# A change to a kernel

A Trainium2 kernel in Tile. Each change is traced through the code before it is run; then its result is given, and at the end why.

## The inputs

From the reference program:

~~~python
D_MODEL = 1024
BATCH = 1
SEQ = 256
DEPTH = 2
CHUNK = 64
Q_BLOCK = 128
ROPE_BASE = 10000.0
LN_EPS = 1e-5
NEG = -1e30
RET_HEADS = 4
RET_DIM = 64
RET_W = RET_HEADS * RET_DIM
MLA_HEADS = 8
MLA_NOPE = 64
MLA_ROPE = 32
MLA_V = 64
MLA_Q_RANK = 256
MLA_KV_RANK = 128
MLA_W = MLA_HEADS * MLA_V
MLSTM_HEADS = 4
MLSTM_DIM = 64
MLSTM_W = MLSTM_HEADS * MLSTM_DIM
MLSTM_CONV = 4
MIX_W = RET_W + MLA_W + MLSTM_W
IN_SIZES = (RET_W, RET_W, RET_W, RET_W, MLA_Q_RANK, MLA_KV_RANK, MLA_ROPE, MLSTM_W, MLSTM_W, MLSTM_W, MLSTM_W, MLSTM_HEADS, MLSTM_HEADS)
IN_IS_VALUE = (False, False, True, False, False, False, False, False, False, True, False, False, False)
D_IN = sum(IN_SIZES)
D_FF = 2816
N_EXPERTS = 8
TOP_K = 2
D_FF_EXPERT = 3584
N_DENSE = (DEPTH + 1) // 2
N_MOE = DEPTH // 2
DN_ALPHA = (2 * DEPTH) ** 0.25
DN_BETA = (8 * DEPTH) ** -0.25
kernel_name = 'hybrid_retention_mla_mlstm_moe_block'
~~~

The reference program's inputs, by name, type and shape:

~~~text
x: float32 [1, 256, 1024]
w_in: float32 [2, 1024, 2472]
ret_gn_w: float32 [2, 256]
mla_q_norm_w: float32 [2, 256]
mla_w_uq: float32 [2, 256, 768]
mla_kv_norm_w: float32 [2, 128]
mla_w_ukv: float32 [2, 128, 1024]
mlstm_conv_w: float32 [2, 4, 512]
mlstm_conv_b: float32 [2, 512]
mlstm_b_i: float32 [2, 4]
mlstm_b_f: float32 [2, 4]
mlstm_gn_w: float32 [2, 256]
w_out: float32 [2, 1024, 1024]
ln1_w: float32 [2, 1024]
ln1_b: float32 [2, 1024]
ffn_w_gate: float32 [1, 1024, 2816]
ffn_w_up: float32 [1, 1024, 2816]
ffn_w_down: float32 [1, 2816, 1024]
moe_router: float32 [1, 1024, 8]
moe_w_gate: float32 [1, 8, 1024, 3584]
moe_w_up: float32 [1, 8, 1024, 3584]
moe_w_down: float32 [1, 8, 3584, 1024]
ln2_w: float32 [2, 1024]
ln2_b: float32 [2, 1024]
~~~

## The kernel

This version passes the check below. Parts that the changes do not touch are left out, as marked.

~~~python
import math
from contextlib import ExitStack
import numpy as np
import concourse.bass as bass
import concourse.tile as tile
from concourse import mybir
from concourse.bass import ds
from concourse._compat import with_exitstack
F32 = mybir.dt.float32
F32R = mybir.dt.float32r
BF16 = mybir.dt.bfloat16
I32 = mybir.dt.int32
AF = mybir.ActivationFunctionType
OP = mybir.AluOpType
AX = mybir.AxisListType
P = 128
S = 256
D = 1024
KT = D // P
# ... lines 20 to 31 left out
MHL, MHM = 6, 4
# ... lines 33 to 38 left out
BEHF = 1
FINE = 8
BEHR = 0
KEEP = {2, 4, 6, 7, 8, 10, 11, 12, 13, 14, 19, 25, 26, 27, 29, 31, 33, 36, 38, 40, 44, 46, 54, 56, 59, 61, 63, 64, 67, 69, 74, 75, 78, 84, 85, 86, 87, 88, 90, 97, 101, 103, 106, 108, 110, 112, 113, 115, 116, 117, 119, 122, 123, 124, 125, 129, 131, 132, 135, 137, 139, 142, 144, 146, 147, 149, 150, 152, 157, 159, 162, 165, 169, 171, 173, 175, 177, 178, 179, 182, 183, 185, 187}
BEHL = ((0, 0), (0, 1), (1, 0))
WR = (20, 55, 90)
XPOOL = ((0, 0), (0, 1), (1, 1))
RSH = (0, 1)
RXS = (1,)
CF = 0
WF = 0
WM = 5
WARM_NS = 60
W0 = 25
W00 = 60
LT = 1
LX = 11
W1 = 0
FDN = 7
WHERE = [None] * 4 + ["e1r"] * 5 + ["wp"] * (MHL - MHM) + ["eb"] * NEB
# ... lines 59 to 64 stand in the diff
NS = D_FE // 512
ORDER = [(0, 4), (1, 5), (2, 6), (3, 7)]
UNITS = [(e, s) for pair in ORDER for s in range(NS) for e in pair]
LATS = [{
        "ln": 25450, "conv": 10850, "lf": 4300, "scan": 1800, "soft": 5750, "copy": 1150, "dw": 3950, "cw": 150,
        "norm": 7150, "cell": 14450, "center": 7150, "turned": 400, "top": 3550, "latent": 6600, "gif": 400,
        "latent_free": 10500, "turn_free": 1000, "c": 650, "ur_free": 1700, "pcl_free": 0, "u": 50,
        "conv_free": 5800, "mqk": 8650, "v_free": 1050, "v": 1700, "up_free": 0, "qk": 2950, "vm_free": 100,
        "vm": 250, "pt_free": 1250, "att_free": 4750, "att": 0, "cell_free": 650, "rot_free": 850, "rqk": 3700,
        "rv_free": 0, "rv": 1200, "ret_free": 14450, "ln_skip": 300, "p_latent": 0, "p_conv": 11, "p_rot": 9,
        "p_out": 9, "p_proj": 12, "p_gates": 2, "p_up": 2, "p_att": 10, "p_cell": 2, "p_cell_out": 8, "p_ret": 2,
        "p_ret_out": 9},
    {
        "ln": 106150, "conv": 2250, "lf": 3800, "scan": 12000, "soft": 4500, "copy": 1750, "dw": 2650, "cw": 5500,
        "norm": 7300, "cell": 22500, "center": 3150, "turned": 1450, "top": 2300, "latent": 5950, "gif": 650,
        "latent_free": 10400, "turn_free": 500, "c": 1450, "ur_free": 450, "pcl_free": 0, "u": 0,
        "conv_free": 6950, "mqk": 300, "v_free": 450, "v": 1400, "up_free": 2750, "qk": 2600, "vm_free": 1100,
        "vm": 1600, "pt_free": 1000, "att_free": 3250, "att": 500, "cell_free": 1150, "rot_free": 300, "rqk": 4700,
        "rv_free": 0, "rv": 1200, "ret_free": 140450, "ln_skip": 2000, "p_latent": 5, "p_conv": 3, "p_rot": 6,
        "p_out": 2, "p_proj": 12, "p_gates": 5, "p_up": 7, "p_att": 1, "p_cell": 9, "p_cell_out": 4, "p_ret": 2,
        "p_ret_out": 0}]
def host_constants():
# ... lines 87 to 104 left out
    for h in range(RH):
        g = math.log(1.0 - 2.0 ** (-5.0 - h))
        d = np.where(diff >= 0, np.exp(np.maximum(diff, 0) * g) * 0.125, 0.0).astype(f32)
        dec.append(d)
# ... lines 109 to 125 left out
    for k in KEPT + EARLY + [k for k in c if k not in KEPT + EARLY + LATE] + LATE:
        off[k] = (o, c[k].shape[1])
        o += c[k].shape[1]
        cols.append(c[k].astype(f32))
# ... lines 130 to 143 left out
        self.time = None
    def fire(self, drv, dt):
        self.time = drv.t + dt
class Driver:
# ... lines 148 to 158 left out
    def add(self, prio, gen):
        self.n += 1
        self.chains.append([prio, self.n, gen, W(), self.t])
    def free(self, dt):
        self.released.append(self.t + dt)
    def ready(self, c):
        w = c[3]
        r = c[4] + w.dt
        for e in w.ev:
            if e.time is None:
# ... lines 169 to 177 left out
    def run(self):
        while self.chains:
            when = [(self.ready(c), c) for c in self.chains]
            now = [c for r, c in when if r <= self.t]
            if not now:
                self.t = min(r for r, _ in when)
# ... lines 184 to 189 left out
            try:
                c[3] = next(c[2])
# ... lines 192 to 194 left out
class Feed:
    def __init__(self):
        self.pieces, self.there, self.places, self.ahead = [], [], {}, AHEAD
        self.halves, self.done, self.behind, self.conv, self.free = [], 0, [], CONV, 0
    def add(self, *pieces, place=None):
        self.pieces += [(f, place) for f in pieces]
    def load(self, n):
        while n > 0 and self.pieces:
            f, place = self.pieces[0]
            if place is not None and place not in self.places:
                return
            self.pieces.pop(0)
            piece = Piece(self, f(*([self.places[place]] if place else [])))
            self.there.append(piece)
            n -= 1
    def next(self):
        self.load(self.ahead + 1 - len(self.there))
        return self.there.pop(0)
    def split(self, n):
        while self.done < min(n, len(self.halves)):
# ... lines 215 to 219 left out
class Piece:
    def __init__(self, feed, make):
        self.feed, self.make, self.out, self.n = feed, make, [None, None], len(feed.halves)
        feed.halves += [(self, 0), (self, 1)]
    def __getitem__(self, i):
        self.feed.split(self.n + i + 1 + self.feed.conv)
        return self.out[i]
@with_exitstack
def tile_hybrid_block(
    ctx: ExitStack, tc: tile.TileContext,
    x, x_t, w_in, mla_w_uq, mla_w_ukv, small, vecs, w_out, ln1_w, ln1_b, ffn_wg, ffn_wu, ffn_wd,
    router, moe_wg, moe_wu, moe_wd, ln2_w, ln2_b, cst, out, stop=None, dbg=None,
):
    nc = tc.nc
    pe, act, dve, pool, sp = nc.tensor, nc.scalar, nc.vector, nc.gpsimd, nc.sync
    def enter(*a, **k):
        return ctx.enter_context(tc.tile_pool(*a, **k))
    def gap(pl, n, tag):
        pl.tile([P, n // 4], F32, tag=tag, bufs=1, name=tag)
    ring = enter(name="ring", bufs=NRING)
    whl = enter(name="whl", bufs=MHL)
    bigp = enter(name="bigp", bufs=4)
# ... lines 242 to 245 left out
    def big(shape, dtype=F32R):
        return bigp.tile([P] + shape, dtype, tag="big", name="big")
# ... lines 248 to 257 left out
    def piece(src, a, b, by_col=False, pair=None, raw=None, cut=None, fine=False):
# ... lines 259 to 268 left out
        elif cut is None:
            sp.dma_start(wv, src)
        else:
            sp.dma_start(wv[:, :a // 2], src[:, :a // 2])
            cut.append(lambda: sp.dma_start(wv[:, a // 2:], src[:, a // 2:]))
        def half(i):
# ... lines 275 to 281 left out
            with ExitStack() as st:
                for i_ in feed.behind if feed.done > feed.free else ():
                    st.enter_context(tc.issue_after(i_))
                if feed.done - 1 in KEEP:
                    st.enter_context(tc.issue_after(next(j for j in reversed(nc.cur_bb.bb.instructions) if j.engine == dve.engine)))
                for c in ([(slice(None), j) for j in range(a_)] if a_ > 1 else [(slice(None), slice(None), slice(j * 512, j * 512 + 512)) for j in range(2)]) if fine else [slice(None)]:
                    act.copy(hv[c], src_[c])
# ... lines 289 to 294 left out
    def next_pair(moe=False):
        if moe and len(pairs) > MHM:
            routes["spare"] = ["wp%d" % i for i in pairs[MHM:]]
            del pairs[MHM:]
        pairs.append(pairs.pop(0))
# ... lines 300 to 304 left out
    feed = Feed()
    cuts = []
    def mm3(ps, s, m, first, last):
        pe.matmul(ps, s[0], m[0], start=first, stop=False)
        pe.matmul(ps, s[0], m[1], start=False, stop=False)
        pe.matmul(ps, s[1], m[0], start=False, stop=last)
    def mm3r(ps, s, m, first, last):
        pe.matmul(ps, s[0], m[0], start=first, stop=False)
        pe.matmul(ps, s[1], m[0], start=False, stop=False)
        pe.matmul(ps, s[0], m[1], start=False, stop=last)
    def split_from_psum(hi, lo, ps):
        act.copy(hi, ps)
        dve.tensor_tensor(lo, ps, hi.bitcast(F32), op=OP.subtract)
    def warm(n, of=None):
        pz = bank()
        of = ident.bitcast(BF16) if of is None else of
        for _ in range(n):
# ... lines 322 to 325 left out
    def transposed_x(xT, t):
        for half in range(2):
            pt = bank()
            for j in range(4):
                k = half * 4 + j
                pe.transpose(pt[:, j * P:(j + 1) * P], x_sb[:, t, k * P:(k + 1) * P], ident)
            v = pt.rearrange("p (j n) -> p j n", j=4)
            split_from_psum(xT[0][:, half * 4:half * 4 + 4, t * P:(t + 1) * P],
                            xT[1][:, half * 4:half * 4 + 4, t * P:(t + 1) * P], v)
    def rstd_of(mp, dst, var, n, more=None):
        v = mp.tile([P, n], F32, tag="rs_v", bufs=3, name="rs_v")
        t_ = mp.tile([P, n], F32, tag="rs_t", bufs=3, name="rs_t")
        if more is None:
# ... lines 339 to 343 left out
        for _ in range(3):
# ... lines 345 to 371 left out
    def norm_shift(t, rs, lb, src=None, done=None):
        src = x_sb[:, t] if src is None else src
# ... lines 374 to 378 left out
    def bcast_row(mp, src, n, tag, bufs=1):
# ... lines 380 to 383 left out
    def new_xT(part):
        xTs[part] = [big([KT, S]) for _ in range(2)]
        return xTs[part]
    def turn_x(part):
        def f(t):
            if t == 0:
                new_xT(part)
            transposed_x(xTs[part], t)
        return f
    def mixer_weights(l):
# ... lines 394 to 397 left out
        def by_channel(c0):
            return [lambda: piece(win[:, :, c0:c0 + 256], KT, 256)]
        feed.add(*by_token(0, 424, cuts if l == 0 else None), *by_channel(424), *by_channel(680), *by_token(936, 512), *by_channel(1448),
                 *by_channel(1704), *by_token(1960, 512))
        feed.add(*[lambda k0=k0: piece(wo[:, k0:k0 + 2], 2, D, pair=pair_in_one) for k0 in (2, 4)])
        feed.add(*[lambda k0=k0: piece(wo[:, k0:k0 + 2], 2, D) for k0 in (6, 0)])
# ... lines 404 to 412 left out
    def mixer(l, mq, ml, tabs, then):
        LAT = LATS[l]
        drv = Driver()
        early = ExitStack()
        mp = early.enter_context(phase("m%da" % l))
# ... lines 418 to 420 left out
        qT, kT = [big([MH, S], F32)[:96] for _ in range(2)]
# ... lines 422 to 428 left out
        def m3(ps, s, m, first, last):
            mm(ps, s[0], m[0], first, False)
            mm(ps, s[0], m[1], False, False)
            mm(ps, s[1], m[0], False, last)
        def m3r(ps, s, m, first, last):
            mm(ps, s[0], m[0], first, False)
            mm(ps, s[1], m[0], False, False)
            mm(ps, s[0], m[1], False, last)
        def take(name="pm"):
            drv.taken += 1
            return bank(name)
# ... lines 440 to 476 left out
        if l == 0:
            xv2 = x_t.rearrange("(k p) n -> p k n", p=P)
            xr = ring.tile([P, PIECE], F32, tag="w", name="xr").rearrange("p (k n) -> p k n", k=KT)
            for j in range(4):
                hs_ = slice(2 * j, 2 * j + 2)
                sp.dma_start(xr[:, hs_], xv2[:, hs_])
                act.copy(xT[0][:, hs_], xr[:, hs_])
                dve.tensor_tensor(xT[1][:, hs_], xr[:, hs_], xT[0][:, hs_].bitcast(F32), op=OP.subtract)
                if j % 2 == 0:
                    feed.load(1)
                else:
                    cuts.pop()()
# ... lines 489 to 492 left out
        if l == 0:
            feed.load(1)
            cme, pc, rows = mixer_tables(0, mp, ml)
            sp.dma_start(ck, cst[:, :_NKEPT])
        for n in range(2):
            feed.load(1)
# ... lines 499 to 506 left out
        def next_piece():
            used[0] += 1
            for f in hooks.pop(used[0], []):
                f()
            return feed.next()
        def token_group(n, together, done):
            yield W(banks=2)
            outs = [take() for _ in range(2)]
            pcs = []
            order = [(t, k) for k in range(KT) for t in range(2)] if together else [(t, k) for t in range(2) for k in range(KT)]
            for t, k in order:
                if k // 4 >= len(pcs):
                    pcs.append(next_piece())
# ... lines 520 to 524 left out
                m3(outs[t][:, :n], xs(k, t), (p_[0][:, k % 2], p_[1][:, k % 2]), k == 0, k == KT - 1)
                if k == KT - 1:
                    done(t, outs[t])
                yield W()
        def channel_group(done):
            yield W(banks=1)
            pcs = next_piece()
            ps = take()
            for k in range(KT):
                for j in range(2):
                    p_ = pcs[k // 4]
                    m3r(ps[:, j * S:(j + 1) * S], [q[:, k % 4, j * P:(j + 1) * P] for q in p_],
                        (xT[0][:, k], xT[1][:, k]), k == 0 and j == 0, k == KT - 1 and j == 1)
                if k == KT - 1:
# ... lines 539 to 545 left out
        def latent(t, ps):
# ... lines 547 to 550 left out
            act.activation(sq, ps[:, :256], AF.Square, scale=1.0 / 16, accum_out=ss[:, 0:1])
            act.activation(sq[:, :128], ps[:, 256:384], AF.Square, scale=128 ** -0.5, accum_out=ss[:, 1:2])
            rs = ml.tile([P, 2], F32, tag="ssr", bufs=2, name="ssr")
            rstd_of(ml, rs, ss, 2)
            if (l, t) in BEHL:
                feed.behind = [nc.cur_bb.bb.instructions[-1]]
# ... lines 557 to 572 left out
            pt = take()
            for j in range(4):
                tr(pt[:, j * P:(j + 1) * P], cn[:, j * P:(j + 1) * P], ident)
            tsl = slice(t * P, (t + 1) * P)
            for j in range(2):
                act.mul(cqT[:, j, tsl], pt[:, j * P:(j + 1) * P], pc[:, 20 + j:21 + j])
            act.mul(ckT[:, tsl], pt[:, 256:384], pc[:, 22:23])
            dve.tensor_copy(kT[64:, :, tsl], pt[64:96, None, 384:512].to_broadcast([32, MH, P]))
# ... lines 581 to 585 left out
        def gates():
# ... lines 587 to 590 left out
            act.activation(lf, lf, AF.Exp, scale=-1.0)
# ... lines 592 to 594 left out
            pu = take()
            mm(pu[:4, :S], lf[:, 0], ntri, True, False)
            mm(pu[:4, P:S], lf[:, 1], ntri[:, :P], False, False)
            mm(pu[:4, :P], gif[:, 0, 0], ident, False, False)
            mm(pu[:4, P:S], gif[:, 1, 0], ident, False, True)
            ur = ml.tile([4, S], F32, tag="t1", bufs=T1, name="ur")
            mr = ml.tile([4, S], F32, tag="t1", bufs=T1, name="mr")
            dve.tensor_copy(ur, pu[:4, :S])
            dve.tensor_copy(nselr, C("nsel"))
            dve.tensor_tensor_scan(mr, ur, ur, -3.0e38, op0=OP.max, op1=OP.max)
            act.copy(mrs[:4, :S], mr)
            dve.tensor_tensor(mrs[32:36, :S], mr, mrs[:4, :S].bitcast(F32), op=OP.subtract)
            act.copy(mrs[:4, S:], mrs[:4, P:S].bitcast(F32))
            act.copy(mrs[32:36, S:], mrs[32:36, P:S].bitcast(F32))
            drv.free(LAT["ur_free"])
            yield W(dt=LAT["scan"], banks=1)
            pcl = take()
# ... lines 612 to 620 left out
            pv = pcl[:, :16].rearrange("p (t g h) -> p t g h", t=2, g=2)
            dve.tensor_copy(uc, pv[:, :, 0])
            act.activation(emt, pv[:, :, 1], AF.Exp)
# ... lines 624 to 627 left out
        def conv_done(g):
            def done(ps):
                drv.add(LAT["p_conv"], conv(g, ps))
            return done
        def conv(g, ps):
            y = mp.tile([P, 2, S], F32, tag="t2", bufs=T2, name="y")
            th = mp.tile([P, 2, S], F32, tag="t2", bufs=T2, name="th")
            for j in range(2):
                c = 2 * g + j
                src = ps[:, j * S:(j + 1) * S]
                act.activation(y[:, j], src, AF.Identity, scale=pc[:, 12 + c:13 + c], bias=pc[:, 16 + c:17 + c])
# ... lines 639 to 645 left out
            yield W(dt=LAT["conv"])
            act.activation(th, y, AF.Tanh, scale=0.5)
# ... lines 648 to 656 left out
        def cell_values_done(t, ps):
            act.copy(vaug[:, t, :, :64], ps[:, :256].rearrange("p (h e) -> p h e", h=4))
            act.activation(og[:, t], ps[:, 256:], AF.Tanh, scale=0.5)
# ... lines 660 to 663 left out
        def up():
            yield W(ev=ev_c, banks=2)
            prs = []
            for j in range(2):
                pr = take()
# ... lines 669 to 671 left out
                act.copy(raw, pr[:, :S])
                prs.append((pr, raw))
                yield W()
            for j in range(2):
                yield W(banks=1)
                pn = take()
# ... lines 678 to 681 left out
                for r in range(2):
                    act.copy(qT[:64, 4 * j + r:4 * j + r + 3:2], pn[64 * r:64 * r + 64].rearrange("p (i n) -> p i n", i=2))
                drv.free(LAT["up_free"])
                yield W(banks=1)
                pk = take()
# ... lines 687 to 701 left out
            for t in range(2):
                yield W(banks=1)
                pvm = take()
                mm(pvm, ckT[:, t * P:(t + 1) * P], ukv[:, 512:], True, True)
                act.copy(vm[:, t], pvm)
# ... lines 707 to 709 left out
        ev_att = [Ev() for _ in range(6)]
        scale = 96 ** -0.5
        units = [(0, 0), (0, 1), (1, 0), (1, 1), (1, 2), (1, 3)]
        def attention():
            while units:
                t, g = units.pop(0)
# ... lines 716 to 719 left out
                ps = take()
# ... lines 721 to 727 left out
                dve.tensor_scalar(mx[:, :nh], mx[:, :nh], -scale, None, op0=OP.mult)
# ... lines 729 to 731 left out
                for i in range(nh):
                    act.activation(prv[:, i], pv3[:, i], AF.Exp, scale=scale, bias=mx[:, i:i + 1], accum_out=sm[:, i:i + 1])
# ... lines 734 to 740 left out
                act.copy(pT, ps)
                yield W(dt=LAT["copy"], ev=[ev_vm])
# ... lines 743 to 750 left out
                split_from_psum(aT[0][:, k0:k0 + n2, t * P:(t + 1) * P], aT[1][:, k0:k0 + n2, t * P:(t + 1) * P],
# ... lines 752 to 757 left out
        def merged(src, dst, t, ev):
            pt = take()
            for j in range(2):
                tr(pt[:, j * P:(j + 1) * P], src[:, j * P:(j + 1) * P], ident)
            if t == 0:
                dst["all"] = mq.tile([P, 2, 2, 2, P], F32R, tag=dst["tag"], name="mT")
            dst[t] = [dst["all"][:, t, i] for i in range(2)]
            split_from_psum(dst[t][0], dst[t][1], pt[:, :256].rearrange("p (j n) -> p j n", j=2))
            drv.free(LAT["att_free"])
            ev.fire(drv, LAT["att"])
        def norm(src, wgts, dst, evs, lat):
# ... lines 769 to 777 left out
            for t in range(2):
# ... lines 779 to 784 left out
                os_.append(of)
# ... lines 786 to 791 left out
        ev_dw = [Ev() for _ in range(4)]
        def cell():
            while heads:
                h = heads.pop(0)
                j = h // 2
                yield W(banks=1, ev=[ev_u])
                ps = take()
# ... lines 799 to 815 left out
        def cell_out():
            yield W(banks=2, ev=ev_dw + [ev_v])
            pss = [take() for _ in range(2)]
# ... lines 819 to 831 left out
            for _ in range(2):
# ... lines 833 to 843 left out
        def rotation(g, ps):
            raw = mp.tile([P, 2, S], F32, tag="t2", bufs=T2, name="rraw")
            act.copy(raw, ps.rearrange("p (j n) -> p j n", j=2))
            yield W(dt=LAT["copy"])
# ... lines 848 to 859 left out
        def retention_values_done(t, ps):
            act.copy(rv[:, t], ps[:, :256])
            act.activation(rg[:, t], ps[:, 256:], AF.Tanh, scale=0.5)
# ... lines 863 to 868 left out
        ev_ar = [Ev() for _ in range(4)]
        def retain():
            while rheads:
                h = rheads.pop(0)
                yield W(banks=1, ev=ev_rqk)
                ps = take()
# ... lines 875 to 884 left out
        def retain_out():
            yield W(banks=1, ev=ev_ar + [ev_rv])
            ps = take()
            pv = ps.rearrange("p (t h e) -> p t h e", t=2, h=4)
            for h in range(4):
                hs = slice(h * 64, (h + 1) * 64)
                weigh(lambda t: pv[:, t, h], ars[h], rv[:, 0, hs], rv[:, 1, hs])
            drv.free(LAT["ret_free"])
            ev_ret[0].fire(drv, 0)
            yield from norm(lambda t, h: pv[:, t, h], [rg[:, 0], rg[:, 1]], rT, ev_rT, LAT["norm"])
# ... lines 895 to 905 left out
        def output(t):
            if t == 0:
                for k0 in range(2):
                    lwb.append(bcast_row(mq, (ln1_w, ln1_b)[k0][l], D, "m4", 2))
            yield W(banks=2)
            pmix = [take("pmix") for _ in range(2)]
# ... lines 912 to 915 left out
            for n in range(4):
# ... lines 917 to 925 left out
                if len(wo_pcs) <= n:
                    wo_pcs.append(next_piece())
# ... lines 928 to 944 left out
            if t == 1:
                feed.split_more(AT_END)
            residual_norm(mq, t, pmix, *lwb)
            if t == 1 and BEH:
                feed.behind = [nc.cur_bb.bb.instructions[-1]]
# ... lines 950 to 953 left out
        def end_early():
            yield W(ev=ev_att + ev_cell + ev_ret)
            early.close()
            if l == 1:
                m1s.close()
                feed.places["e1r"] = e1r.enter_context(phase("e1r"))
                feed.load(len(WHERE) + len(ONCE) - len(feed.there))
# ... lines 961 to 965 left out
        for _ in range(3):
            drv.add(LAT["p_att"], attention())
        for _ in range(2):
# ... lines 969 to 976 left out
    def ffn_weights():
# ... lines 978 to 980 left out
        for f2 in range(D_FF // 256):
            for w in (wg, wu):
                feed.add(lambda w=w, f2=f2: piece(w[:, :, f2 * 256:(f2 + 1) * 256], KT, 256, by_col=f2 > 0))
            feed.add(lambda pl, f2=f2: piece(wd[:, 2 * f2:2 * f2 + 2], 2, D, pair=pair_of(pl, FDN)), place="f0")
    def ffn(mp, then):
# ... lines 986 to 992 left out
        def down(t, hT, pw):
            for h in range(2):
                if seen[t] == 0:
                    acc[t][h] = bank("acc")
                mm3(acc[t][h], [q[:, t * P:(t + 1) * P] for q in hT],
                    [q[:, 0, h * 512:(h + 1) * 512] for q in pw], seen[t] == 0, seen[t] == nf - 1)
            seen[t] += 1
        def split(dst, src):
            act.copy(dst[0], src)
# ... lines 1002 to 1005 left out
        hTs = [new_h() for _ in range(2)]
        feed.conv = CF
        pg, pu, pdn = feed.next(), feed.next(), feed.next()
        sgs = []
        for t in range(2):
            if t == 1:
                warm(WF)
                transposed_x(xT, t)
                if BEHF:
                    feed.behind = [nc.cur_bb.bb.instructions[-1]]
                feed.conv = CONV
            ps = bank()
            for j, pw in enumerate((pg, pu)):
                for k in range(KT):
                    mm3(ps[:, j * S:(j + 1) * S], [q[:, k, t * P:(t + 1) * P] for q in xT],
                        [q[:, k % 4] for q in pw[k // 4]], k == 0, k == KT - 1)
            sg = mp.tile([P, S], F32, tag="sg", bufs=3, name="sg")
            act.activation(sg, ps[:, :S], AF.Silu)
            dve.tensor_tensor(sg, sg, ps[:, S:], op=OP.mult)
            sgs.append(sg)
        todo = []
        for f2 in range(1, nf // 2):
            if f2 == 3:
                bias = bias_logits(mp)
            if f2 in (3, 6):
                next(bias)
            prev = pdn
            pg, pu, pdn = feed.next(), feed.next(), feed.next()
            for i in range(2):
                ft = 2 * f2 + i
                ps = bank()
                for j, pw in enumerate((pg, pu)):
                    for k in range(KT):
                        mm3r(ps[:, j * S:(j + 1) * S], [q[:, k] for q in pw[i]],
                             (xT[0][:, k], xT[1][:, k]), k == 0, k == KT - 1)
                sg = mp.tile([P, S], F32, tag="sg", bufs=3, name="sg")
                hT = new_h()
                act.activation(sg, ps[:, :S], AF.Silu)
                dve.tensor_tensor(sg, sg, ps[:, S:], op=OP.mult)
                split(hT, sg)
                if ft == 2:
                    for t in range(2):
                        pt = bank()
                        for n in range(2):
                            pe.transpose(pt[:, n * P:(n + 1) * P], sgs[t][:, n * P:(n + 1) * P], ident)
                        for n in range(2):
                            split([q[:, t * P:(t + 1) * P] for q in hTs[n]], pt[:, n * P:(n + 1) * P])
                    todo += [(0, 0, hTs[0], prev[0]), (1, 0, hTs[0], prev[0]), (0, 1, hTs[1], prev[1]), (1, 1, hTs[1], prev[1])]
                else:
                    late = []
                    for d in todo:
                        if d[0] == 1 and d[1] >= nf - HOLD:
                            late.append(d)
                        else:
                            down(d[0], *d[2:])
                    todo = late
                todo += [(t, ft, hT, pdn[i]) for t in range(2)]
        feed.load(feed.ahead)
        for t in range(2):
            for d in todo:
                if d[0] == t:
                    down(t, *d[2:])
# ... lines 1068 to 1070 left out
    def moe_weights():
# ... lines 1072 to 1078 left out
        def add(src, a, b):
            where = place()
            fine = count[0] > 6 * len(UNITS) - FINE
            if where in ONCE:
                feed.add(lambda pl: piece(src, a, b, raw=(pl, "x" if where == "xp" else XG[ORDER[1][int(where[2])]]), pair=of_moe, fine=fine), place=where)
            elif where == "wp":
                spare[0] += 1
                feed.add(lambda pl, i=spare[0] % (MHL - MHM): piece(src, a, b, raw=(pl, routes["spare"][i]), pair=of_moe, fine=fine), place=where)
            elif where:
                feed.add(lambda pl: piece(src, a, b, raw="big" if where == "eb" else (pl, WHERE.count(where)), pair=of_moe, fine=fine), place=where)
            else:
                feed.add(lambda: piece(src, a, b, pair=of_moe, fine=fine))
# ... lines 1091 to 1096 left out
        def quarters(w):
# ... lines 1098 to 1103 left out
            def half(h):
                hv, lv = [q.rearrange("p (k n) -> p k n", k=2) for q in next_pair(True)]
                for k in range(2):
                    act.copy(hv[:, k], tv[:, k, h])
# ... lines 1108 to 1112 left out
        prev = None
        for e, s_ in UNITS:
            whole(wg[e], s_)
            whole(wu[e], s_)
            if prev:
                rows_(wd[prev[0]], prev[1])
            prev = (e, s_)
        add(wd[prev[0]][:, -4:-2], 2, D)
        feed.add(lambda: quarters(wd[prev[0]]))
# ... lines 1122 to 1125 left out
    slots = small_tile(4 * NE, "slots").rearrange("p (t e i) -> p t e i", t=2, i=2)
    slot = slots[:, :, :, 0]
    lgs = [(small_tile(NE, "lg%d" % t), small_tile(NE, "m8%d" % t)) for t in range(2)]
    routes = {}
    def split_x(t):
        xh, xl = routes["x"]
        for h in range(2):
            c = slice(h * 512, (h + 1) * 512)
            act.copy(xh[:, t, c], x_sb[:, t, c])
            (pool if (t, h) in XPOOL else dve).tensor_tensor(xl[:, t, c], x_sb[:, t, c], xh[:, t, c].bitcast(F32), op=OP.subtract)
    brow, crow = small_tile(NE, "brow"), small_tile(NE, "crow")
    def router_columns(pl):
        rt = pl.tile([P, KT, NE], F32, tag="rt", name="rt")
        act.dma_start(rt, router[0].rearrange("(k p) e -> p k e", p=P))
        return rt
    def route_tables(pl):
# ... lines 1142 to 1145 left out
        wcol = pl.tile([P, KT], F32, tag="wcol", name="wcol")
        act.dma_start(wcol, small[1][:, 31:])
        pool.tensor_tensor(rt, rt, wcol[:, :, None].to_broadcast([P, KT, NE]), op=OP.mult)
        routes["rt"], routes["tri"], routes["pool"] = rt, tri, pl
    def bias_logits(pl):
        cols = pl.tile([P, 2, KT], F32, tag="cols", name="cols")
        rt = router_columns(pl)
        shares = pl.tile([P, 2, NE, KT], F32, tag="shares", name="shares")
# ... lines 1154 to 1157 left out
        for a in range(2):
            pool.tensor_tensor(shares[:, a], rt.rearrange("p k e -> p e k"), cols[:, a, None].to_broadcast([P, NE, KT]), op=OP.mult)
# ... lines 1160 to 1163 left out
        act.copy(brow, pb[:, :NE])
        act.mul(crow, pb[:, NE:2 * NE], -1.0)
        yield
    def route(mp, t, mv, lw, lb):
        if t == 0:
            routes["xf"] = big([2, KT, P], F32)
            routes["x"] = [big([2, D]) for _ in range(2)]
            routes["pcm"] = bank()
        xf, pcm, rt, tri = routes["xf"][:, t], routes["pcm"], routes["rt"], routes["tri"]
        for half in range(2):
            pt = bank()
            for j in range(4):
                k = half * 4 + j
                pe.transpose(pt[:, j * P:(j + 1) * P], x_sb[:, t, k * P:(k + 1) * P], ident)
            act.copy(xf[:, half * 4:half * 4 + 4], pt.rearrange("p (j n) -> p j n", j=4))
# ... lines 1179 to 1182 left out
        for k in range(KT):
            pe.matmul(pl[:, :NE], xf[:, k], rt[:, k], start=(k == 0), stop=(k == KT - 1))
# ... lines 1185 to 1188 left out
        with tc.issue_after(nc.cur_bb.bb.instructions[-1]) if t in RSH else ExitStack():
# ... lines 1190 to 1205 left out
        if t == 1:
            again = routes["pool"].tile([P, NE], F32, tag="again", name="again")
            dve.tensor_scalar(again, pcm[:, 2 * NE:3 * NE], float(HALF), float(HALF), op0=OP.is_le, op1=OP.mult)
            dve.tensor_tensor(slots[:, :, :, 1], slot, again[:, None, :].to_broadcast([P, 2, NE]), op=OP.add)
            routes["last"] = nc.cur_bb.bb.instructions[-1]
            for t in range(2):
                with tc.issue_after(routes["sel"]) if t in RXS else ExitStack():
                    split_x(t)
    def moe(mp, free_order):
        nonlocal x_sb
        fold = mp.tile([P, HALF], F32R, tag="fold", name="fold")
# ... lines 1217 to 1219 left out
        feed.load(len(WHERE) + len(ONCE) - len(feed.there))
        def gather_places(two):
            return ([mp.tile([P, KT, 2, P], F32R, tag=XG[e], name="xg") for e in two],
                    mp.tile([P, 2, 2, P], F32R, tag="oh", bufs=OHB, name="oh"))
        first_places = gather_places(ORDER[0])
# ... lines 1225 to 1227 left out
        act.copy(fold, ident[:, HALF:])
        many = {}
        def load_counts(*es):
            for e in es:
                many[e] = nc.values_load(counts[:, e:e + 1], engines=[mybir.EngineType.PE], min_val=0, max_val=S)
# ... lines 1233 to 1236 left out
                gs = mp.tile([P, 1], F32, tag="gs", bufs=2, name="gs")
                dve.tensor_scalar(nm, m8[:, 0:1], -1.0, None, op0=OP.mult)
                act.activation(lg, lg, AF.Exp, bias=nm)
                dve.scalar_tensor_tensor(gate[:, t], lg, 1.0, sel[:, t], op0=OP.mult, op1=OP.mult, accum_out=gs)
                dve.reciprocal(gs, gs)
                dve.tensor_scalar(gate[:, t], gate[:, t], gs, None, op0=OP.mult)
        def fullest():
            mxr = mp.tile([2 * NE, 1], F32, tag="mxr", name="mxr")
            mxf = mp.tile([1, 1], F32, tag="mxf", name="mxf")
            cnt = mp.tile([1, NE], F32, tag="cnt", name="cnt")
            pmx = bank()
            pe.transpose(pmx[:2 * NE, :P], sf, ident)
            dve.tensor_reduce(mxr, pmx[:2 * NE, :P], axis=AX.X, op=OP.max)
            yield
            pe.transpose(pmx[:1, :2 * NE], mxr, ident[:2 * NE, :2 * NE])
            dve.tensor_reduce(mxf, pmx[:1, :2 * NE], axis=AX.X, op=OP.max)
            dve.tensor_copy(full, mxf)
            dve.tensor_reduce(cnt, pmx[:1, :2 * NE].rearrange("p (t e) -> p e t", t=2), axis=AX.X, op=OP.max)
            dve.tensor_copy(counts, cnt)
# ... lines 1256 to 1261 stand in the diff
                dve.tensor_tensor(oh[:, t].rearrange("p i (j s) -> p i j s", j=2),
                                  iota.rearrange("p (j s) -> p j s", j=2)[:, None].to_broadcast([P, 2, 2, HALF]),
                                  slots[:, t, two[0]:two[1] + 1:two[1] - two[0]][:, :, :, None].to_broadcast([P, 2, 2, HALF]), op=OP.is_equal)
            for i, e in enumerate(two):
                state[e] = [xg[i], None, None]
            yield
            for k in range(KT):
                ps = bank()
                for part, src in enumerate((xh, xl)):
                    for t in range(2):
# ... lines 1272 to 1280 stand in the diff
                gsl = mp.tile([P, 1], F32, tag="gsl", bufs=3, name="gsl")
                for t in range(2):
# ... lines 1283 to 1293 stand in the diff
        gapped = []
        tasks = []
        def little():
            while tasks:
                try:
                    next(tasks[0])
                    return
                except StopIteration:
                    tasks.pop(0)
        def products(e, todo):
            def plain():
                for ps, st, m, first, last in todo:
                    mm3(ps, (st[:, 0], st[:, 1]), m, first, last)
            if e not in many:
                plain()
                return
            with tc.If(many[e] > HALF) as cmp:
                plain()
            with cmp.Else():
                for part in range(2):
                    for ps, st, m, first, last in todo:
# ... lines 1315 to 1321 stand in the diff
                if k % 4 == 0:
# ... lines 1323 to 1346 stand in the diff
            with tc.If(many[e] > HALF) as cmp:
                for j in range(4):
                    pe.transpose(pt[:, j * P:(j + 1) * P], hs[e, s][:, j * P:(j + 1) * P], ident)
            with cmp.Else():
                for j in range(4):
                    for i in range(2):
                        c = j * P + i * HALF
                        pe.transpose(pt[:, c:c + HALF], hs[e, s][:HALF, j * P:(j + 1) * P], ident[:HALF, :HALF])
            if last:
                hT = mp.tile([P, 4, 2, P], F32R, tag=XG[5], name="hl")
            else:
                if not gapped:
                    gap(mp, GAPS[1], "gap1")
# ... lines 1360 to 1368 stand in the diff
            for j in range(2):
                pw = feed.next()
                last = (e, s, j) == (*UNITS[-1], 1)
                for i in range(2):
                    products(e, [(z[e][h], hT[:, 2 * j + k],
# ... lines 1374 to 1381 stand in the diff
            zb = mp.tile([P, 2, 2, 512], F32R, tag=XG[e], name="zb")
            def scale(h):
                zh, zl = zb[:, h, 0], zb[:, h, 1]
                act.mul(zh, zz[h], gsl)
                dve.scalar_tensor_tensor(zl, zz[h], gsl, zh.bitcast(F32), op0=OP.mult, op1=OP.subtract)
            def back(t, h, whole=None):
                ps = bank()
                if whole is None:
                    for part in range(2):
                        pe.matmul(ps, ohT[:, t * P:(t + 1) * P], zb[:, h, part], start=(part == 0), stop=(part == 1))
                else:
                    pe.matmul(ps, ohT[:, t * P:(t + 1) * P].bitcast(F32), whole, start=True, stop=True)
                ys = x_sb[:, t, h * 512:(h + 1) * 512]
                if sums is None:
                    dve.tensor_tensor(ys, ys, ps, op=OP.add)
                else:
# ... lines 1398 to 1405 stand in the diff
                    yield
            else:
                scale(0)
                zf = mp.tile([P, 512], F32, tag="sgm", bufs=SGM, name="zf")
                act.mul(zf, zz[1], gsl)
                for t in range(2):
                    back(t, 0)
                for t in range(2):
                    back(t, 1, zf)
# ... lines 1415 to 1445 stand in the diff
                    pool.tensor_tensor(x_sb[:, t], xh[:, t].bitcast(F32), xl[:, t].bitcast(F32), op=OP.add)
                    pool.tensor_scalar(x_sb[:, t], x_sb[:, t], ALPHA, None, op0=OP.mult)
            if s == 3 and e == ORDER[i_][0] and i_ + 1 < len(ORDER):
                tasks.append(gather(ORDER[i_ + 1]))
            if s > 1:
                little()
            prev = (e, s)
        lwb = big([PIECE], F32)
        lw, lb = lwb[:, :D], lwb[:, D:]
        for v, dst in ((ln2_w, lw), (ln2_b, lb)):
# ... lines 1456 to 1465 stand in the diff
            for e in range(NE):
                oh = mp.tile([P, 2, P], F32, tag="oh", bufs=OHB, name="oh2")
                for t in range(2):
                    dve.tensor_scalar(oh[:, t], iota, float(CAP), slot[:, t, e:e + 1], op0=OP.add, op1=OP.is_equal)
                xg = mp.tile([P, KT, P], F32, tag="xg0", name="xg2")
                for k in range(KT):
                    ps = bank()
                    n = 0
                    for src in (xh, xl):
                        for t in range(2):
                            pe.matmul(ps[:, :P], src[:, t, k * P:(k + 1) * P].bitcast(F32), oh[:, t], start=(n == 0), stop=(n == 3))
                            n += 1
                    act.copy(xg[:, k], ps[:, :P])
                z2_ = mp.tile([P, 2, 512], F32, tag="xg2", name="z2")
                z2 = [z2_[:, h] for h in range(2)]
                for h in range(2):
                    dve.memset(z2[h], 0.0)
                with tc.For_i(0, D_FE, P) as f0:
                    wg_ = ring.tile([P, PIECE], F32, tag="w", name="wgx")
                    wu_ = ring.tile([P, PIECE], F32, tag="w", name="wux")
                    wd_ = ring.tile([P, PIECE], F32, tag="w", name="wdx")
                    wgv = wg_[:, :D].rearrange("p (k f) -> p k f", k=KT)
                    wuv = wu_[:, :D].rearrange("p (k f) -> p k f", k=KT)
# ... lines 1489 to 1492 left out
                    for j, wv in enumerate((wgv, wuv)):
                        for k in range(KT):
                            pe.matmul(ps[:, j * P:(j + 1) * P], wv[:, k], xg[:, k], start=(k == 0), stop=(k == KT - 1))
                    hT = mp.tile([P, 512], F32, tag="sgm", bufs=SGM, name="hT2")[:, :P]
                    act.activation(hT, ps[:, :P], AF.Silu)
                    dve.tensor_tensor(hT, hT, ps[:, P:2 * P], op=OP.mult)
                    for h in range(2):
                        po = bank()
                        pe.matmul(po, hT, wd_[:, h * 512:(h + 1) * 512], start=True, stop=True)
                        dve.tensor_tensor(z2[h], z2[h], po, op=OP.add)
                pt = bank()
                ohT = mp.tile([P, S], F32, tag="ohT", bufs=3, name="ohT2")
                gsl = mp.tile([P, 1], F32, tag="gsl", bufs=3, name="gsl2")
                for t in range(2):
                    pe.transpose(pt[:, t * P:(t + 1) * P], oh[:, t], ident)
                for t in range(2):
                    pe.matmul(pt[:, S:S + 1], oh[:, t], gate[:, t, e:e + 1], start=(t == 0), stop=(t == 1))
                act.copy(ohT, pt[:, :S])
                dve.tensor_copy(gsl, pt[:, S:S + 1])
                for h in range(2):
                    dve.tensor_scalar(z2[h], z2[h], gsl, None, op0=OP.mult)
                    for t in range(2):
                        ps = bank()
                        pe.matmul(ps, ohT[:, t * P:(t + 1) * P], z2[h], start=True, stop=True)
# ... lines 1517 to 1522 left out
        var = [mp.tile([P, 2], F32, tag="lnvar", bufs=2, name="lnvar") for _ in range(2)]
        for t in range(2):
# ... lines 1525 to 1527 left out
            for h in range(2):
                act.activation(bank(), x_sb[:, t, h * 512:(h + 1) * 512], AF.Square, bias=mean[:, 0:1], scale=D ** -0.5, accum_out=var[t][:, h:h + 1])
# ... lines 1530 to 1536 left out
    def phase(name, side="left"):
        return tc.tile_pool(name=name, bufs=1, side=side, reuse_waits="tile")
    act.preload_act_table_set("exp_and_others")
    order = ctx.enter_context(ExitStack())
    order.enter_context(tc.manual_schedule(engines={mybir.EngineType.PE}))
# ... lines 1542 to 1548 left out
    e1r, m1s = ExitStack(), ExitStack()
    with phase("m1r", "right") as mr:
        tabs = mixer_tables(1, m1s.enter_context(phase("m1s")), mr)
        with phase("f0") as mp:
            feed.places["f0"] = mp
            ffn(mp, turn_x("m1"))
        dump("x1", x_sb)
        ctx.enter_context(e1r)
# ... lines 1557 to 1559 left out
    with phase("e1", "right") as mp:
        feed.places["e1"] = feed.places["eb"] = feed.places["xg0"] = feed.places["xg1"] = mp
        feed.places["wp"], feed.places["xp"] = whl, xpool
        moe(mp, order.close)
def host_layout(a):
# ... lines 1565 to 1568 left out
    d["w_in"] = np.concatenate([w[:, :, i:j] for _, i, j in cut], -1)
# ... lines 1570 to 1573 left out
    per_channel = [a["mlstm_conv_w"].reshape(DEPTH, 16, P), a["mlstm_conv_b"].reshape(DEPTH, 4, P),
                   a["mla_q_norm_w"].reshape(DEPTH, 2, P), a["mla_kv_norm_w"].reshape(DEPTH, 1, P), a["ln1_b"].reshape(DEPTH, KT, P), a["ln1_w"].reshape(DEPTH, KT, P)]
# ... lines 1576 to 1583 left out
def kernel(**inputs):
# ... lines 1585 to 1589 left out
    for name, a in host_layout({n: np.asarray(v) for n, v in inputs.items()}).items():
        arrays[f"in_{name}_dram"] = a
        args.append(nc.dram_tensor(f"in_{name}_dram", a.shape, mybir.dt.from_np(a.dtype), kind="ExternalInput").ap())
    for i, (shape, dtype) in enumerate(_OUTS):
        dt = mybir.dt.from_np(np.dtype(dtype))
        args.append(nc.dram_tensor(f"out_{i}_dram", shape, dt, kind="ExternalOutput").ap())
# ... lines 1596 to 1599 left out
~~~

## The check

Each version is built for the chip and then run in the instruction-level simulator with its race detector on. The run must end, and the outputs must be finite and agree with the reference within bounds. A version can fail by a data race, a semaphore race, a deadlock, NaN or inf, wrong values, a read of memory that it has not written, or a refusal by the build. The simulator fills memory that was never written with NaN and refuses most reads of bytes that still belong to an earlier tile. Tile gives a tile its slot at its first write; tiles of one tag take their slots in the order in which the code first writes them, while other ready work may be reordered; a deadlock over slots is found when the kernel is built.

## Change 1, to the kernel above

~~~diff
--- before.py
+++ after.py
@@ -59,6 +59,7 @@
 ONCE = ["xg0", "xg1", "xp"]
 XG = ["xg%d" % i for i in (0, 2, 0, 2, 1, 3, 1, 3)]
 CAP = 128
+LATE_EVICTIONS = False
 HALF = CAP // 2
 GAPS = 32, 160, 160
 SGM, HTB, OHB = 2, 1, 1
@@ -1256,6 +1257,18 @@
             yield
             load_counts(*ORDER[0])
         state = {}
+        waiting = None
+        def soon(f):
+            if waiting is None or not LATE_EVICTIONS:
+                f()
+            else:
+                waiting.append(f)
+        def soon_one():
+            if waiting:
+                waiting.pop(0)()
+        def soon_all():
+            while waiting:
+                waiting.pop(0)()
         def gather(two):
             xg, oh = first_places if two == ORDER[0] else gather_places(two)
             for t in range(2):
@@ -1272,9 +1285,16 @@
                         pe.matmul(ps[:, part * S:(part + 1) * S], src[:, t, k * P:(k + 1) * P],
                                   oh[:, t].rearrange("p i s -> p (i s)"), start=(t == 0), stop=(t == 1))
                 pv = ps.rearrange("p (a i s) -> p a i s", a=2, i=2)
-                act.copy(xg[0][:, k], pv[:, :, 0])
-                dve.tensor_copy(xg[1][:, k], pv[:, :, 1])
+                def take(k=k, pv=pv):
+                    act.copy(xg[0][:, k], pv[:, :, 0])
+                    dve.tensor_copy(xg[1][:, k], pv[:, :, 1])
+                soon(take)
                 yield
+            if two != ORDER[0]:
+                load_counts(*two)
+            state[two] = oh
+        def way_back(two):
+            oh = state.pop(two)
             for i, e in enumerate(two):
                 pt = bank()
                 ohT = mp.tile([P, S], F32R, tag="ohT", bufs=3, name="ohT")
@@ -1283,11 +1303,11 @@
                     pe.transpose(pt[:, t * P:(t + 1) * P], oh[:, t, i].bitcast(F32), ident)
                 for t in range(2):
                     pe.matmul(pt[:, S:S + 1], oh[:, t, i].bitcast(F32), gate[:, t, e:e + 1], start=(t == 0), stop=(t == 1))
-                act.copy(ohT, pt[:, :S])
-                dve.tensor_copy(gsl, pt[:, S:S + 1])
+                def take(pt=pt, ohT=ohT, gsl=gsl):
+                    act.copy(ohT, pt[:, :S])
+                    dve.tensor_copy(gsl, pt[:, S:S + 1])
+                soon(take)
                 state[e][1:] = [ohT, gsl]
-                if two != ORDER[0]:
-                    load_counts(e)
                 yield
         z = {}
         hs = {}
@@ -1315,7 +1335,7 @@
                         both = st.rearrange("p a s -> p (a s)")[:, HALF:HALF + P]
                         pe.matmul(ps, both, m[part], start=first and part == 0,
                                   stop=last and part == 1)
-        def half_mm(e, after=None):
+        def half_mm(e, after={}):
             xg = state[e][0]
             ps = bank()
             for k in range(0, KT, 2):
@@ -1323,24 +1343,25 @@
                     pcs = feed.next()
                 m = pcs[k % 4 // 2]
                 products(e, [(ps, xg[:, k + i], [q[:, i] for q in m], k + i == 0, k + i == KT - 1) for i in range(2)])
-                if k == 2 and after:
-                    after()
-            if e not in many:
-                return ps, None
-            low = mp.tile([P, 512], F32R, tag="sgm", bufs=SGM, name="low")
-            act.copy(low[HALF:], ps[HALF:])
-            return ps, low
+                soon_one()
+                after.get(k // 2, lambda: None)()
+            return ps, [] if e in many else None
+        def lower(ps, low):
+            if low is not None:
+                low.append(mp.tile([P, 512], F32R, tag="sgm", bufs=SGM, name="low"))
+                act.copy(low[0][HALF:], ps[HALF:])
         def folded(e, ps, low):
             if low is not None:
+                low, = low
                 with tc.If(many[e] <= HALF) as cmp:
                     pe.matmul(ps[:HALF], fold[HALF:], low[HALF:], start=False, stop=True, skip_group_check=True)
                 with cmp.Else():
                     pe.matmul(ps[:HALF, :8], fold[:HALF], fold[:HALF, :8], start=False, stop=True, skip_group_check=True)
-        def hidden(e, s, pg, pu):
-            sg = mp.tile([P, 512], F32, tag="sgm", bufs=SGM, name="sgm")
-            act.activation(sg, pg, AF.Silu)
-            dve.tensor_tensor(sg, sg, pu, op=OP.mult)
-            hs[e, s] = sg
+        def hidden(e, s, pg):
+            hs[e, s] = mp.tile([P, 512], F32, tag="sgm", bufs=SGM, name="sgm")
+            act.activation(hs[e, s], pg, AF.Silu)
+        def hidden_times(e, s, pu):
+            dve.tensor_tensor(hs[e, s], hs[e, s], pu, op=OP.mult)
         def turn(e, s):
             last = (e, s) == UNITS[-1]
             pt = bank()
@@ -1360,9 +1381,9 @@
                 hT = mp.tile([P, 4, 2, P], F32R, tag="hT", bufs=HTB, name="hT")
                 if not gapped:
                     gapped.append(gap(mp, GAPS[2], "gap2"))
-            split_from_psum(hT[:, :, 0], hT[:, :, 1], pt.rearrange("p (j s) -> p j s", j=4))
             hs[e, s] = hT
-        def down(e, s, between=None):
+            return lambda: split_from_psum(hT[:, :, 0], hT[:, :, 1], pt.rearrange("p (j s) -> p j s", j=4))
+        def down(e, s, after={}):
             if s == 0:
                 z[e] = [bank("z") for _ in range(2)]
             hT = hs.pop((e, s))
@@ -1374,8 +1395,8 @@
                                   [q[:, k] for q in pw[h]] if last else [q[:, 0, h * 512:(h + 1) * 512] for q in pw[k]],
                                   s == 0 and j == k == 0, s == NS - 1 and j == k == 1)
                                  for k, h in ([(0, i), (1, i)] if last else [(i, 0), (i, 1)])])
-                if between and j == 0:
-                    between()
+                    soon_one()
+                    after.get(2 * j + i, lambda: None)()
         def scatter(e, sums=None):
             _, ohT, gsl = state.pop(e)
             zz = z.pop(e)
@@ -1398,8 +1419,9 @@
                     dve.scalar_tensor_tensor(ys, ys, 1.0, ps, op0=OP.mult, op1=OP.add, accum_out=sums[t][:, h:h + 1])
             if sums is None:
                 for h in range(2):
-                    scale(h)
+                    soon(lambda h=h: scale(h))
                 yield
+                soon_all()
                 for t in range(2):
                     for h in range(2):
                         back(t, h)
@@ -1415,31 +1437,43 @@
         if BEHR is not None:
             feed.behind, feed.free = [routes["last"]], feed.done + BEHR
         first = gather(ORDER[0])
-        for _ in range(KT + 1):
-            next(first)
+        for _ in first:
+            pass
         gates()
         tasks.append(fullest())
-        tasks.append(first)
+        tasks.append(way_back(ORDER[0]))
         prev = None
+        waiting = []
+        inner = ExitStack()
+        inner.enter_context(tc.manual_schedule(engines={mybir.EngineType.Activation, mybir.EngineType.DVE}))
+        feed.conv = MHM - 1
         for i_, (e, s) in [(i // (2 * NS), u) for i, u in enumerate(UNITS)]:
+            if s == 0:
+                soon_all()
+            end = (e, s) == UNITS[-1]
             pg, low_g = half_mm(e)
             little()
+            split_hidden = turn(*prev) if prev else lambda: None
+            pu, low_u = half_mm(e, {0: split_hidden, 1: lambda: lower(pg, low_g), 3: lambda: folded(e, pg, low_g)})
+            little()
             if prev:
-                turn(*prev)
-            pu, low_u = half_mm(e, lambda: folded(e, pg, low_g))
-            little()
-            def finish():
-                folded(e, pu, low_u)
-                hidden(e, s, pg, pu)
-                if (e, s) == UNITS[-1]:
-                    turn(e, s)
-            if prev:
-                down(*prev, finish)
+                def product():
+                    folded(e, pu, low_u)
+                    hidden(e, s, pg)
+                    if end:
+                        hidden_times(e, s, pu)
+                down(*prev, {0: lambda: lower(pu, low_u), 1 if end else 2: product,
+                             3: (lambda: turn(e, s)()) if end else lambda: hidden_times(e, s, pu)})
                 if prev[1] == NS - 1:
                     tasks.append(scatter(prev[0]))
+                    if prev[0] == ORDER[i_ - 1][1]:
+                        tasks.append(way_back(ORDER[i_]))
                     little()
             else:
-                finish()
+                lower(pu, low_u)
+                folded(e, pu, low_u)
+                hidden(e, s, pg)
+                hidden_times(e, s, pu)
             if (e, s) == (0, 2):
                 x_sb = xpool.tile([P, 2, D], F32, tag="x", name="x_sb")
                 for t in range(2):
@@ -1456,10 +1490,12 @@
             sp.dma_start(dst, bass.AP(tensor=v.tensor, offset=v[1].offset, ap=[[0, P], [1, D]]))
         while tasks:
             little()
+        soon_all()
         down(*prev)
         sums = [mp.tile([P, 2], F32, tag="sums", bufs=2, name="sums") for _ in range(2)]
         for _ in scatter(prev[0], sums):
             pass
+        inner.close()
         free_order()
         v = nc.values_load(full, min_val=0, max_val=S)
         with tc.If(v > CAP):
~~~

### Trace

1. The diff, in order.
 - `LATE_EVICTIONS = False` is a new constant.
 - `soon`, `soon_one`, `soon_all` and `waiting = None` form a queue of deferred PSUM readers.
 - `gather` wraps its copies in `take`, ends with `load_counts(*two)` and stores `state[two] = oh`. Its tail becomes `way_back` (tags `oh`, `ohT`, `gsl`).
 - `half_mm` takes a dict `after` and returns `[]` or None. `lower` makes the `low` tile (tag `sgm`, 2 slots).
 - `hidden` is split in two, and `turn` returns its split as a lambda.
 - `down` takes a dict, and `scatter` uses `soon`.
 - The main loop is reordered, ACT and DVE go under `manual_schedule`, and `feed.conv = MHM - 1` = 3.
 - The end adds `soon_all()` and `inner.close()`.

2. Can a deferred reader leave a tile unwritten before its use? `if waiting is None or not LATE_EVICTIONS: f()` is true on both sides of the moment `waiting = []` is set, because the constant is False. Each `take` and each `scale` therefore runs on the spot, and `waiting` stays empty. In `gather`, `take` binds `k` and `pv` by default arguments, and in `way_back` its tiles `pt`, `ohT` and `gsl`. The queue is inert.

3. Are the keys and closures right? `half_mm` steps k = 0, 2, 4, 6, so `k // 2` is 0, 1, 2, 3, and each key of `{0, 1, 3}` is met. `down` gives `2*j+i` = 0..3, so `{0, 2, 3}` and the end unit's `{0, 1, 3}` are met. The lambdas read `e, s, pg, pu` of `moe`, not the parameters of `down`, and run within the same trip. `return ps, [] if e in many else None` parses as a pair.

4. Does `low, = low` ever see an empty list?
 - Unit 0 (0,0): `many` is empty, both lows are None, and `lower` does nothing. `fullest` takes two steps.
 - Unit 1 (4,0): pg is made before the third step, so its low is None. The `little()` after it resumes `fullest`, which loads counts for 0 and 4, then takes the first `way_back` step. pu then gets `[]`; `lower` fills it at key 0 and `folded` unpacks it at key 2.
 - Middle units: pg is lowered at key 1 and folded at key 3.
 - End unit: pu is lowered at 0, folded in `product` at 1, turned at 3.

 `many` does not change inside a `half_mm`, since only `load_counts` writes it, and that runs from `little()`. No empty unpack arises.

5. Tag `sgm`, two slots, in traced order. The hidden tile of prev holds slot A, and `turn(*prev)` reads it on PE before pu. `low_g` takes B at key 1, and `folded` reads it at key 3. `low_u` takes A, already read by `turn`. The new hidden tile takes B after `low_g` was folded. The next `low_g` takes A after `folded(e, pu, low_u)`. Every slot's last reader is traced before the next first write. With PE, ACT and DVE all in program order, a cycle would need a later reader, and none exists here.

6. Is hidden data complete before `turn`? `hidden` writes Silu of pg at key 2, `hidden_times` multiplies by pu at key 3, and `turn` comes in the next unit. At the end unit `product` does both, then `turn(e, s)()` transposes and splits. For ordinary units `split_hidden` fires at key 0 of pu, before `down(*prev)` reads hT. `HTB` = 1 suffices: the preceding `down` has read the old hT.

7. Weight pairs: conv 3 with four pairs. Access to half n calls `feed.split(n + 1 + 3)`, so halves n to n+3 are written. The fourth pair last held half n−1. `half_mm` uses `pcs[k % 4 // 2]` and emits its products before the next index. `down` uses `pw[k]` with k = i, or `pw[h]` with h = i at the last piece, so one half per i. The matmuls of n−1 are thus traced before half n+3 is split. Four pairs hold exactly four halves, so this is the tight spot, and it closes. The body of `split` and the value of `CONV` are left out; the count needs only `done` to advance in order.

8. Tasks and state. `for _ in first` exhausts the first gather, so `state[ORDER[0]]` exists before `way_back(ORDER[0])` runs. A later gather has 9 yields and a finishing call, 10 steps. It is appended in local unit 6 (s = 3), with one `little()` there and three in each of units 7 to 13, over 20 in all. It finishes before the next pair's first `half_mm`, and `state[two]` and `many` are set. `way_back(ORDER[i_])` is appended at the next pair's first unit, when prev is (4,6), (5,6) or (6,6). `prev[0] == ORDER[i_ - 1][1]` is false at unit 13 of each pair, including i_ = 0, which compares 0 with 7.

9. `ohT` has 3 slots and `oh` one. Scatters of the old pair precede `way_back` in the FIFO, so old `ohT` tiles have been read. From unit 13 the sequence is scatter(0), then scatter(4), then two `way_back` steps; it drains around unit 4 or 5 of the new pair. The next gather at unit 6 may then write `oh` and the `xg0`/`xg1` slots that zb(0) and zb(4) held. zb(e) is first written after the last `half_mm` on that xg: unit 12 for 0, unit 13 for 4.

10. PSUM: eight banks. z takes at most four for a pair, pg and pu two, pt one, and a task's `ps` one. Scatter's `scale` reads z at once, so z[0] frees at unit 13 and z[4] in the next pair, before both new z pairs exist. Inside `down` only the end unit allocates a bank, for pt, after `hidden_times` has read pu. The Trainium skill states that different engines on one bank and quadrant collide; the accesses still carry Tile's dependencies, and manual order removes none of them.

11. Last trips. `hl` uses `XG[5]` = xg3, which held xg of expert 7; its last reader is the end unit's pu, before key 3. scatter(7) takes xg3 for zb after `down(*prev)` reads hl. `zf` uses `sgm` after `turn` read the hidden tile. `x_sb` is rebuilt at (0,2), before the first `back` at unit 13. `inner.close()` precedes `free_order()`, so the contexts nest. New operands are ACT copies and activations from PSUM and DVE ops with one PSUM input, which those engines may do.

12. Forecast: no step led to a failure. The riskiest new access is the split of half n+3 into the pair of half n−1 with ACT held to program order. It closes with `products(...)` being emitted before the next `pcs[...]` or `pw[...]` index. What remains is the nested manual schedule across the left-out lines. A pass is expected.

Verdict before the run: it passes the check (chance of passing: 77 in 100).

### Result

The version passed the check. It also gave the right result on a Trainium2 chip.

## Why change 1 passed

A near version deadlocked:

~~~text
DeadlockException: Deadlock detected!
Tile ohT_7107 (needed by I-7113, InstTensorCopy from kernel.py::1301) is waiting for a slot of tag 'ohT' (without tag= or offset=, a tile's tag is its name) of pool 'e1' (bufs=3); all of that tag's slots are held by ohT_5107, ohT_5192, ohT_7027.
Tile w_7489 (needed by I-7490, InstDMACopy from kernel.py::270) is waiting for a slot of tag 'w' (without tag= or offset=, a tile's tag is its name) of pool 'e1r' (bufs=5); all of that tag's slots are held by w_6990, w_7046, w_7076, w_7420, w_7452.
Tile w_7599 (needed by I-7600, InstDMACopy from kernel.py::270) is waiting for a slot of tag 'wp1' of pool 'whl' (bufs=1); all of that tag's slots are held by w_7141.
[cut]
~~~

From that version to this one:

~~~diff
--- before.py
+++ after.py
@@ -60,4 +60,5 @@
 XG = ["xg%d" % i for i in (0, 2, 0, 2, 1, 3, 1, 3)]
 CAP = 128
+LATE_EVICTIONS = False
 HALF = CAP // 2
 GAPS = 32, 160, 160
@@ -1259,5 +1260,5 @@
         waiting = None
         def soon(f):
-            if True:
+            if waiting is None or not LATE_EVICTIONS:
                 f()
             else:
@@ -1290,4 +1291,9 @@
                 soon(take)
                 yield
+            if two != ORDER[0]:
+                load_counts(*two)
+            state[two] = oh
+        def way_back(two):
+            oh = state.pop(two)
             for i, e in enumerate(two):
                 pt = bank()
@@ -1303,6 +1309,4 @@
                 soon(take)
                 state[e][1:] = [ohT, gsl]
-                if two != ORDER[0]:
-                    load_counts(e)
                 yield
         z = {}
@@ -1434,9 +1438,9 @@
             feed.behind, feed.free = [routes["last"]], feed.done + BEHR
         first = gather(ORDER[0])
-        for _ in range(KT + 1):
-            next(first)
+        for _ in first:
+            pass
         gates()
         tasks.append(fullest())
-        tasks.append(first)
+        tasks.append(way_back(ORDER[0]))
         prev = None
         waiting = []
@@ -1463,4 +1467,6 @@
                 if prev[1] == NS - 1:
                     tasks.append(scatter(prev[0]))
+                    if prev[0] == ORDER[i_ - 1][1]:
+                        tasks.append(way_back(ORDER[i_]))
                     little()
             else:
~~~

The tight place is tag `ohT`, `bufs=3`, while two pairs overlap.

In the near version `gather` still ended with the `ohT` loop. A later gather is queued at a pair's local unit 6 and takes one `little()` there and three per unit after. Its tenth and eleventh steps, the two `ohT` copies, fall in units 9 and 10. The old pair's first `scatter` is queued only in unit 13. Two old tiles plus one new fill three slots. The message fits: `ohT_7107` waits, held by `ohT_5107`, `ohT_5192`, `ohT_7027`. The owners are likely the old pair and the new pair's first expert.

The change holds ACT to program order, so the `act.copy` into the fourth tile blocks the later `act.mul` of `scale`, which must precede the `back` matmuls that free an old tile. The `w` and `wp1` waits are likely consequences: the `act.copy` conversions stop too.

Here `tasks.append(way_back(ORDER[i_]))` follows `tasks.append(scatter(prev[0]))`, so both old tiles are read before new ones are written. The original kernel had the same early order, but only PE was under `manual_schedule`; ACT could likely run the scatter first.

The deciding rule, slots given at first write and same-tag order kept, is the check's; the program order comes from the code.

The trace in hindsight. Step 9 decided it: "Scatters of the old pair precede `way_back` in the FIFO". It did not ask what happens with the old order under manual ACT.

Step 9 is false in "drains around unit 4 or 5". `scatter` has three yields; scatter(0) takes two steps in unit 13 and its third in the new pair's unit 0, where scatter(4) starts. Both `way_back` steps fall in unit 2, and the generator is exhausted in unit 3.

Step 10 is false in "Inside `down` only the end unit allocates a bank": every `s == 0` call allocates two by `bank("z")`. Step 8 is off by one in "three in each of units 7 to 13": unit 13 calls `little()` four times, once more after it appends the `scatter`; its conclusion stands, because the gather is exhausted in unit 9.

Step 7 leaned on the left-out body of `split`. The pass settles step 12's doubt about the nested manual schedule for this build.

To carry over. When an engine is newly held to program order, check for each rotating tag that the last readers of old tiles, and what they need on that engine, are traced before the write that needs the extra slot.
